# A change to a kernel

A Trainium2 kernel in Tile. Each change is traced through the code before it is run; then its result is given, and at the end why.

## The inputs

From the reference program:

~~~python
D_MODEL = 1024
BATCH = 1
SEQ = 1024
DEPTH = 2
N_MIXERS = 2
N_A = (DEPTH + N_MIXERS - 1) // N_MIXERS
N_B = DEPTH // N_MIXERS
RWKV_HEAD = 64
RWKV_HEADS = D_MODEL // RWKV_HEAD
D_DECAY_LORA = max(32, int(round(1.8 * D_MODEL ** 0.5 / 32)) * 32)
D_AAA_LORA = max(32, int(round(1.8 * D_MODEL ** 0.5 / 32)) * 32)
D_MV_LORA = max(32, int(round(1.3 * D_MODEL ** 0.5 / 32)) * 32)
D_GATE_LORA = max(32, int(round(0.6 * D_MODEL ** 0.8 / 32)) * 32)
GN_EPS = RWKV_HEAD * 1e-5
ATT_HEADS = 16
ATT_HEAD_DIM = D_MODEL // ATT_HEADS
KV_LATENT = 128
IDX_HEADS = 8
IDX_DIM = 64
TOPK_MAX = 256
TOPK_DIV = 4
Q_BLOCK = 128
DSA_PROJ = ATT_HEADS * ATT_HEAD_DIM + KV_LATENT + IDX_HEADS * IDX_DIM + IDX_DIM + IDX_HEADS
REL_BUCKETS = 32
REL_MAX_DIST = 128
FFN_HIDDEN = -(-8 * D_MODEL // (3 * 256)) * 256
DEEPNORM_ALPHA = (2 * DEPTH) ** 0.25
DEEPNORM_BETA = (8 * DEPTH) ** -0.25
LN_EPS = 1e-5
kernel_name = 'hybrid_rwkv7_dsa_deepnorm_adaln'
~~~

The reference program's inputs, by name, type and shape:

~~~text
x: float32 [1, 1024, 1024]
c: float32 [1, 1024]
ada_w: float32 [2, 1024, 6144]
ada_b: float32 [2, 6144]
ln_g: float32 [2, 2, 1024]
ln_b: float32 [2, 2, 1024]
ffn_w_in: float32 [2, 1024, 5632]
ffn_w_out: float32 [2, 2816, 1024]
rwkv_mu: float32 [1, 6, 1024]
rwkv_w_rkv: float32 [1, 3, 1024, 1024]
rwkv_w0: float32 [1, 1024]
rwkv_w1: float32 [1, 1024, 64]
rwkv_w2: float32 [1, 64, 1024]
rwkv_a0: float32 [1, 1024]
rwkv_a1: float32 [1, 1024, 64]
rwkv_a2: float32 [1, 64, 1024]
rwkv_v0: float32 [0, 1024]
rwkv_v1: float32 [0, 1024, 32]
rwkv_v2: float32 [0, 32, 1024]
rwkv_g1: float32 [1, 1024, 160]
rwkv_g2: float32 [1, 160, 1024]
rwkv_k_k: float32 [1, 1024]
rwkv_k_a: float32 [1, 1024]
rwkv_r_k: float32 [1, 16, 64]
rwkv_lnx_g: float32 [1, 1024]
rwkv_lnx_b: float32 [1, 1024]
rwkv_w_out: float32 [1, 1024, 1024]
dsa_w_in: float32 [1, 1024, 1736]
dsa_kv_norm: float32 [1, 128]
dsa_w_uk: float32 [1, 16, 64, 128]
dsa_w_uv: float32 [1, 16, 128, 64]
dsa_w_out: float32 [1, 1024, 1024]
rel_bias: float32 [32, 16]
~~~

## The kernel

This version passes the check below. Parts that the changes do not touch are left out, as marked.

~~~python
import math
from contextlib import ExitStack
import numpy as np
import concourse.bass as bass
import concourse.tile as tile
from concourse import mybir
from concourse._compat import with_exitstack
F32 = mybir.dt.float32
F32R = mybir.dt.float32r
BF16 = mybir.dt.bfloat16
I32 = mybir.dt.int32
I16 = mybir.dt.int16
AF = mybir.ActivationFunctionType
OP = mybir.AluOpType
AX = mybir.AxisListType
PSUM = bass.MemoryType.PSUM
P = 128
T = 1024
D = 1024
KT = D // P
HN = 512
NTT = HN // P
FH = 2816
FT = FH // P
LAG = 2
KAPPA = math.exp(-0.5)
ALPHA = 4.0 ** 0.25
LN_EPS = 1e-5
GN_EPS = 64e-5
RMS_EPS = 1e-6
NEG = -1.0e30
LOWEST = -3.0e38
TOPK = 256
C_ID, C_CEN, C_M, C_M64, C_RST, C_CS, C_CN, C_BLK, C_E4 = 0, 128, 256, 512, 576, 640, 768, 896, 1024
C_ALL = 1025
def constants():
    a = np.zeros((P, C_ALL), np.float32)
    p = np.arange(P)
    a[:, C_ID:C_ID + P] = np.eye(P)
    a[:, C_CEN:C_CEN + P] = np.eye(P) - (p[:, None] // 64 == p[None, :] // 64) / 64.0
    s, t = p % 64, np.arange(64)
    for e in range(2):
        krow = (p // 64) != e
        a[:, C_M + e * 64:C_M + e * 64 + 64] = (s[:, None] < t[None, :]) & krow[:, None]
        a[:, C_M + 128 + e * 64:C_M + 192 + e * 64] = s[:, None] <= t[None, :]
    a[:, C_M64:C_M64 + 64] = s[:, None] > t[None, :]
    a[:, C_RST:C_RST + 64] = (t != 0)[None, :]
    a[:, C_CS:C_CS + P] = np.where(p[None, :] <= p[:, None], 0.0, LOWEST)
    a[:, C_CN:C_CN + P] = np.where(p[None, :] <= p[:, None], 0.0, NEG)
    a[:, C_BLK:C_BLK + P] = p[:, None] // 64 == p[None, :] // 64
    a[0:P:32, C_E4] = 1.0
    oh = np.zeros((32, 384), np.float32)
    for i in range(384):
        n = 255 - i
        if 0 <= n <= 127:
            if n < 16:
                bk = n
            else:
                bk = min(31, 16 + int(np.float32(np.log(np.float32(n / 16.0))) / math.log(8.0) * 16))
            oh[bk, i] += 1.0
            oh[31, i] -= 1.0
    return a, oh
def dap(ap, off, dims):
    return bass.AP(tensor=ap.tensor, offset=ap.offset + off, ap=[list(d) for d in dims])
@with_exitstack
def trunk(ctx, tc, a, out):
    nc = tc.nc
    S = ctx.enter_context
    def pool(st, name, bufs=1, space=None, side=None):
        kw = {} if space is None else {"space": space}
        if side:
            kw["side"] = side
        return st.enter_context(tc.tile_pool(name=name, bufs=bufs, reuse_waits="tile", **kw))
    cp = pool(ctx, "const")
    wp = pool(ctx, "w")
    cur = []
    def banks(st, name, **bufs):
        cur.append((pool(st, name, space=PSUM), bufs))
        st.callback(cur.pop)
    def psx(tag):
        p, bufs = cur[-1]
        return p.tile([P, 512], F32, tag=tag, bufs=bufs[tag], name="ps" + tag)
    psg, pst, psu = (lambda: psx("g")), (lambda: psx("t")), (lambda: psx("u"))
    quad = lambda: [psg(), psg(), psg(), psx("x")]
    mm = nc.tensor.matmul
    V = nc.vector
    A = nc.scalar
    G = nc.gpsimd
    dma = nc.sync.dma_start
    def act(o, i, f=AF.Identity, **kw):
        return A.activation(o, i, f, **kw)
    lastv = [None]
    def sub(eng, lo, x, hi):
        i = eng.tensor_tensor(lo, x, hi.bitcast(F32), op=OP.subtract)
        if eng is V:
            lastv[0] = i
    def hilo(hi, lo, x, eng=G):
        V.tensor_scalar(hi, x, 1.0, None, op0=OP.mult)
        sub(eng, lo, x, hi)
    def gmul(o, x, y):
        G.tensor_tensor(o, x, y, op=OP.mult)
    cst = cp.tile([P, C_ALL], F32, name="cst")
    dma(cst, a["cst"])
    ident = cst[:, C_ID:C_ID + P]
    e4 = cst[:, C_E4:C_E4 + 1]
    NV1, NV2 = 104, 112
    vf = cp.tile([P, NV1 + NV2 + 48], F32, name="vf")
    modf = cp.tile([P, 2, 48], F32, name="modf")
    sa = ExitStack()
    banks(sa, "psA", t=2, u=1, g=2, l=3)
    with ExitStack() as st:
        p0 = pool(st, "p0")
        r1 = p0.tile([P, P], F32, name="r1")
        r2 = p0.tile([P, P], F32, name="r2")
        r3 = p0.tile([P, P], F32, name="r3")
        n = 0
        for nm in ("rwkv_mu", "rwkv_w0", "rwkv_a0", "rwkv_k_k", "rwkv_k_a", "rwkv_r_k", "rwkv_lnx_g", "rwkv_lnx_b"):
            k = 48 if nm == "rwkv_mu" else 8
            if nm in ("rwkv_lnx_g", "rwkv_lnx_b"):
                for b in range(2):
                    dma(r1[n:n + k, 64 * b:64 * b + 64], dap(a[nm], P * b, [[256, 4], [64, 2], [1, 64]]))
            else:
                dma(r1[n:n + k, :], dap(a[nm], 0, [[P, k], [1, P]]))
            n += k
        dma(r2[0:32, :], dap(a["ln_g"], 0, [[P, 32], [1, P]]))
        dma(r2[32:64, :], dap(a["ln_b"], 0, [[P, 32], [1, P]]))
        dma(r2[64:112, :], dap(a["ada_b"], 0, [[P, 48], [1, P]]))
        dma(r3[0:48, :], dap(a["ada_b"], 6 * D, [[P, 48], [1, P]]))
        c8 = p0.tile([8, P], F32, name="c8")
        dma(c8, dap(a["c"], 0, [[P, 8], [1, P]]))
        s8 = p0.tile([8, P], F32, name="s8")
        act(s8, c8, AF.Silu)
        pt = pst()
        nc.tensor.transpose(pt[:, 0:NV1], r1[:NV1, :], ident[:NV1, :NV1])
        nc.tensor.transpose(pt[:, NV1:NV1 + NV2], r2[:NV2, :], ident[:NV2, :NV2])
        nc.tensor.transpose(pt[:, NV1 + NV2:NV1 + NV2 + 48], r3[:48, :], ident[:48, :48])
        nc.tensor.transpose(pt[:, 264:272], s8, ident[:8, :8])
        V.tensor_copy(vf, pt[:, 0:264])
        csr = cp.tile([P, 8, 32], F32, name="csr")
        V.tensor_copy(csr, pt[:, 264:272, None].to_broadcast([P, 8, 32]))
    mu = vf[:, 0:48]
    w0, a0, kkv, kav, rkv, lxg, lxb = (vf[:, 48 + 8 * i:56 + 8 * i] for i in range(7))
    lng = lambda l, s: vf[:, NV1 + (2 * l + s) * 8:NV1 + (2 * l + s) * 8 + 8]
    lnb = lambda l, s: vf[:, NV1 + 32 + (2 * l + s) * 8:NV1 + 40 + (2 * l + s) * 8]
    adb = [vf[:, NV1 + 64:NV1 + 112], vf[:, NV1 + 112:NV1 + 160]]
    ommu = cp.tile([P, 48], F32, name="ommu")
    V.tensor_scalar(ommu, mu, -1.0, 1.0, op0=OP.mult, op1=OP.add)
    omka = cp.tile([P, 8], F32, name="omka")
    V.tensor_scalar(omka, kav, -1.0, 1.0, op0=OP.mult, op1=OP.add)
    ones = cp.tile([P, 1], F32, name="ones")
    V.memset(ones, 1.0)
    mhalf = cp.tile([P, 8], F32, name="mhalf")
    V.memset(mhalf, -0.5)
    gne = cp.tile([P, 1], F32, name="gne")
    V.memset(gne, GN_EPS)
    blk = cst[:, C_BLK:C_BLK + P]
    low = [V, V, G]
    def wst():
        return wp.tile([P, 1024], F32, tag="wst", bufs=3, name="wst")
    def split(st, n=1024, step=512):
        hi, lo = [], []
        for c in range(0, n, step):
            m = min(step, n - c)
            h_ = wp.tile([P, 512], F32R, tag="whi", bufs=6, name="whi")
            l_ = wp.tile([P, 512], F32R, tag="wlo", bufs=6, name="wlo")
            A.copy(h_[:, :m], st[:, c:c + m])
            sub(low[0], l_[:, :m], st[:, c:c + m], h_[:, :m])
            low.append(low.pop(0))
            hi.append(h_)
            lo.append(l_)
        return hi, lo
    def wcols(w, off, ld, ncol=P):
        st = wst()
        dma(st[:, :KT * ncol].rearrange("p (k n) -> p k n", n=ncol), dap(w, off, [[ld, P], [P * ld, KT], [1, ncol]]))
        kp = 512 // ncol
        hi, lo = split(st, KT * ncol, kp * ncol)
        v = lambda t: [t[k // kp][:, k % kp * ncol:k % kp * ncol + ncol] for k in range(KT)]
        return v(hi), v(lo)
    def wrows(w, k0, nk, col, ld, perm=False):
        st = wst()
        st3 = st[:, :nk * 512].rearrange("p (k n) -> p k n", n=512)
        if perm:
            for b in range(2):
                dma(st3[64 * b:64 * b + 64], dap(w, (k0 + b) * P * ld + col, [[ld, 64], [64 * ld, 2], [1, 512]]))
        else:
            dma(st3, dap(w, k0 * P * ld + col, [[ld, P], [P * ld, nk], [1, 512]]))
        hi, lo = split(st, nk * 512)
        return hi, lo
    def mm3(o, lh, ll, rh, rl, first, last):
        mm(o, lh, rh, start=first, stop=False)
        mm(o, lh, rl, start=False, stop=False)
        mm(o, ll, rh, start=False, stop=last)
    bank = ["g"]
    def proj_fm(w, off, ld, xhi, xlo, ncol=P, c=slice(0, 512)):
        wh, wl = wcols(w, off, ld, ncol)
        o = psx(bank[0])
        for k in range(KT):
            mm3(o[:ncol, c], wh[k], wl[k], xhi[k][:, c], xlo[k][:, c], k == 0, k == KT - 1)
        return o
    modd = [tc.dram_tile([48, P], F32, name=f"modd{l}") for l in range(2)]
    def ada(l, j0, j1, stage, tmp):
        for j in range(j0, j1):
            o = psx("l")
            for k2 in range(4):
                st = stage()
                dma(st.rearrange("p (k n) -> p k n", n=512),
                    dap(a["ada_w"], l * D * 6 * D + 2 * k2 * P * 6 * D + j * 512, [[6 * D, P], [P * 6 * D, 2], [1, 512]]))
                for i in range(2):
                    k = 2 * k2 + i
                    q = 32 * (k % 4)
                    mm(o[q:q + 32, :], csr[:, k, :], st[:, i * 512:i * 512 + 512], start=k < 4, stop=k >= 4,
                       skip_group_check=True)
                if k2 < 3:
                    yield
            pm = tmp()
            A.copy(pm, o)
            mp = pst()
            for i in range(4):
                mm(mp[:, i:i + 1], pm[:, i * P:(i + 1) * P], e4, start=i == 0, stop=True, skip_group_check=True)
            V.tensor_tensor(modf[:, l, j * 4:j * 4 + 4], mp[:, 0:4], adb[l][:, j * 4:j * 4 + 4], op=OP.add)
            yield
    def take(gen, n=1000):
        for _ in range(n):
            if next(gen, gen) is gen:
                return
    es = [slice(0, 64), slice(64, 128)]
    def weave(ga, na, gb, nb):
        ia = ib = 0
        while ga or gb:
            if ga and (not gb or ia * nb <= ib * na):
                ia += 1
                ga = None if next(ga, ga) is ga else ga
            else:
                ib += 1
                gb = None if next(gb, gb) is gb else gb
# ... lines 236 to 251 left out
    def ada_done(l, tmp):
        pt = pst()
        nc.tensor.transpose(pt[:48, :P], modf[:, l, :], ident)
        r = tmp()[:48, :P]
        V.tensor_copy(r, pt[:48, :P])
        dma(modd[l], r)
    hsc = cp.tile([P, 4, 8], F32, name="hsc")
    hbi = cp.tile([P, 4, 8], F32, name="hbi")
    def hin_vec(l, s):
        i = 2 * l + s
        sh = modf[:, l, 24 * s:24 * s + 8]
        sc = modf[:, l, 24 * s + 8:24 * s + 16]
        if i == 0:
            V.tensor_scalar(hsc[:, 0, :], sc, 1.0, None, op0=OP.add)
            V.tensor_copy(hbi[:, 0, :], sh)
        else:
            pl, p_s = (i - 1) // 2, (i - 1) % 2
            V.scalar_tensor_tensor(hsc[:, i, :], sc, 1.0, lng(pl, p_s), op0=OP.add, op1=OP.mult)
            V.scalar_tensor_tensor(hbi[:, i, :], sc, 1.0, lnb(pl, p_s), op0=OP.add, op1=OP.mult)
            V.tensor_tensor(hbi[:, i, :], hbi[:, i, :], sh, op=OP.add)
    BW = 384
    bsd = tc.dram_tile([16, P * (BW + 1)], F32, name="bsd")
    def bias_table():
        st = wst()
        rb_, oh_, gr = st[0:32, 0:16], st[0:32, 128:512], st[0:16, 512:896]
        dma(rb_, a["rel_bias"])
        dma(oh_, a["onehot"])
        o = pst()
        mm(o[:16, 0:BW], rb_, oh_, start=True, stop=True)
        V.tensor_copy(gr, o[:16, 0:BW])
        dma(bsd.rearrange("h (q i) -> h q i", i=BW + 1)[:, :, 0:BW], gr[:, None, :].to_broadcast([16, P, BW]))
    with ExitStack() as st:
        ta = pool(st, "ada0")
        take(ada(0, 0, 4, lambda: ta.tile([P, D], F32, tag="ast", bufs=12, name="ast"),
                 lambda: ta.tile([P, 512], F32, tag="pm", bufs=2, name="pm")))
    hin_vec(0, 0)
    zd = [[tc.dram_tile([HN, D], F32, name=f"z{i}_{h}") for h in range(2)] for i in range(3)]
    bkd = [tc.dram_tile([P, KT, 2, HN], F32, name=f"bkd{h}") for h in range(2)]
    vad = [tc.dram_tile([P, 3, KT, HN], F32, name=f"var{h}") for h in range(2)]
    nsd = [tc.dram_tile([KT, P, HN], F32, name=f"nsd{h}") for h in range(2)]
    tsd = [tc.dram_tile([128, 64, 64], F32, name=f"tsd{h}") for h in range(2)]
    t1d = [tc.dram_tile([128, 32, 32], F32, name=f"t1d{h}") for h in range(2)]
    sgd = [tc.dram_tile([160, HN], F32, name=f"sgd{h}") for h in range(2)]
    bod = [tc.dram_tile([P, KT, HN], F32, name=f"bod{h}") for h in range(2)]
    g2d = tc.dram_tile([160, D], F32, name="g2d")
    for e in range(2):
        for b in range(2):
            dma(dap(g2d, e * P + b * 64, [[D, 160], [256, 4], [1, 64]]), dap(a["rwkv_g2"], e * 64 + b * P, [[D, 160], [256, 4], [1, 64]]))
    f1 = cp.tile([P, KT, 16], F32, name="f1")
    f2 = cp.tile([P, KT, 16], F32, name="f2")
    hcar = cp.tile([P, KT], F32, name="hcar")
    def ptile(p1, tag="tmp", bufs=7):
        return p1.tile([P, HN], F32, tag=tag, bufs=bufs, name=tag)
    def mixer(hf, p1, h):
        def mix(m, ft):
            t = ptile(p1)
            act(t, h[ft][:, 1:513], scale=ommu[:, m * 8 + ft:m * 8 + ft + 1])
            V.scalar_tensor_tensor(t, h[ft][:, 0:512], mu[:, m * 8 + ft:m * 8 + ft + 1], t, op0=OP.mult, op1=OP.add)
            return t
        return mix
    def rwkv_head(hf, p1, res):
        h = [p1.tile([P, 513], F32, tag="h", bufs=8, name="h") for _ in range(KT)]
        for ft in range(KT):
            if hf == 0:
                V.memset(h[ft][:, 0:1], 0.0)
            else:
                V.tensor_copy(h[ft][:, 0:1], hcar[:, ft:ft + 1])
        for tt in range(NTT):
            xt = wst()
            dma(xt, a["x"][0, hf * HN + tt * P:hf * HN + tt * P + P, :])
            for q in range(2):
                pt = pst()
                for i in range(4):
                    ft = q * 4 + i
                    nc.tensor.transpose(pt[:, i * P:(i + 1) * P], xt[:, ft * P:(ft + 1) * P], ident)
                for i in range(4):
                    ft = q * 4 + i
                    ho, hi_ = h[ft][:, 1 + tt * P:1 + (tt + 1) * P], pt[:, i * P:(i + 1) * P]
                    if q == 0:
                        act(ho, hi_, scale=hsc[:, 0, ft:ft + 1], bias=hbi[:, 0, ft:ft + 1])
                    else:
                        V.tensor_scalar(ho, hi_, hsc[:, 0, ft:ft + 1], hbi[:, 0, ft:ft + 1], op0=OP.mult, op1=OP.add)
            yield
        if hf == 0:
            for ft in range(KT):
                V.tensor_copy(hcar[:, ft:ft + 1], h[ft][:, 512:513])
        mix = mixer(hf, p1, h)
        lr = lambda: p1.tile([P, 1024], F32, tag="lr", bufs=2, name="lr")
        wa = lr().rearrange("p (k n) -> p k n", n=128)
        dma(wa[:, :, 0:64], dap(a["rwkv_w1"], 0, [[64, P], [64 * P, KT], [1, 64]]))
        dma(wa[:, :, 64:128], dap(a["rwkv_a1"], 0, [[64, P], [64 * P, KT], [1, 64]]))
        ga = lr().rearrange("p (k n) -> p k n", n=128)
        dma(ga, dap(a["rwkv_g1"], 0, [[160, P], [160 * P, KT], [1, 128]]))
        gb_ = p1.tile([P, KT, 32], F32, tag="lr2", name="lr2")
        dma(gb_, dap(a["rwkv_g1"], 128, [[160, P], [160 * P, KT], [1, 32]]))
        pa, pg, pg2 = psx("l"), psx("l"), psx("l")
        for ft in range(KT):
            f, l = ft == 0, ft == KT - 1
            xw, xa, xg = mix(3, ft), mix(4, ft), mix(5, ft)
            mm(pa[0:64, :], wa[:, ft, 0:64], xw, start=f, stop=l, skip_group_check=True)
            mm(pa[64:128, :], wa[:, ft, 64:128], xa, start=f, stop=l, skip_group_check=True)
            mm(pg, ga[:, ft, :], xg, start=f, stop=l)
            mm(pg2[:32, :], gb_[:, ft, :], xg, start=f, stop=l)
            if ft % 2 == 1:
                yield
        tw = ptile(p1, "tw", 1)
        act(tw[0:64, :], pa[0:64, :], AF.Tanh)
        A.copy(tw[64:128, :], pa[64:128, :])
        for src, r0, n in ((pg, 0, 128), (pg2, 128, 32)):
            t = ptile(p1)
            act(t[:n, :], src[:n, :], AF.Sigmoid)
            dma(sgd[hf][r0:r0 + n, :], t[:n, :])
        w2 = lr()
        dma(w2[0:64, :], a["rwkv_w2"][0])
        dma(w2[64:128, :], a["rwkv_a2"][0])
        res += [h, tw, w2]
        yield
    def rwkv_proj(hf, p1, head, between, betweenv):
        tmp = lambda tag="tmp", bufs=7: ptile(p1, tag, bufs)
        h, tw, w2 = head
        mix = mixer(hf, p1, h)
        def mix2(m):
            hi, lo = [], []
            for ft in range(KT):
                t = mix(m, ft)
                hi.append(p1.tile([P, HN], F32R, tag="xs", bufs=20, name="xs"))
                lo.append(p1.tile([P, HN], F32R, tag="xs", bufs=20, name="xs"))
                hilo(hi[ft], lo[ft], t, V if ft % 3 == 2 else G)
            return hi, lo
        dd, av = [], []
        rstb = cst[:, None, C_RST:C_RST + 64].to_broadcast([P, 8, 64])
        rst = tmp("rst", 1)
        V.tensor_copy(rst.rearrange("p (c t) -> p c t", t=64), rstb)
        def low_rank_out():
            for ft in range(KT):
                o = psg()
                mm(o, w2[0:64, ft * P:(ft + 1) * P], tw[0:64, :], start=True, stop=True)
                sg = tmp()
                act(sg, o, AF.Sigmoid, bias=w0[:, ft:ft + 1])
                o = psg()
                mm(o, w2[64:128, ft * P:(ft + 1) * P], tw[64:128, :], start=True, stop=True)
                av.append(p1.tile([P, HN], F32, tag="ak", bufs=16, name="av"))
                act(av[ft], o, AF.Sigmoid, bias=a0[:, ft:ft + 1])
                cs = tmp()
                V.tensor_tensor_scan(cs, rst, sg, 0.0, op0=OP.mult, op1=OP.add)
                c3 = cs.rearrange("p (c t) -> p c t", t=64)
                d = p1.tile([P, 8, 65], F32, tag="d", bufs=8, name="d")
                V.tensor_tensor(d[:, :, 1:65], c3, c3[:, :, 31:32].to_broadcast([P, 8, 64]), op=OP.subtract)
                V.tensor_scalar(d[:, :, 0], c3[:, :, 31], -1.0, None, op0=OP.mult)
                dd.append(d)
        def spill(arr, t):
            if arr in "bk":
                for e in range(2):
                    dma(bkd[hf][64 * e:64 * e + 64, spill.ft, "bk".index(arr) ^ e, :], t[64 * e:64 * e + 64, :])
            else:
                dma(vad[hf][:, "var".index(arr), spill.ft, :], t)
        v3 = lambda t: t.rearrange("p (c t) -> p c t", t=64)
        xh, xl = mix2(1)
        low_rank_out()
        kt, rn = [], []
        def k_rest(ft):
            spill.ft = ft
            kkn = rn[ft]
            act(kkn, kkn, AF.Ln)
            act(kkn, kkn, AF.Exp, scale=-0.5)
            em = p1.tile([P, 8, 65], F32, tag="em", bufs=2, name="em")
            act(em, dd[ft], AF.Exp, scale=KAPPA)
            act(dd[ft], dd[ft], AF.Exp, scale=-KAPPA)
            V.tensor_copy(f1[:, ft, hf * 8:hf * 8 + 8], dd[ft][:, :, 64])
            V.tensor_copy(f2[:, ft, hf * 8:hf * 8 + 8], em[:, :, 0])
            V.scalar_tensor_tensor(kkn, kt[ft], kkv[:, ft:ft + 1], kkn, op0=OP.mult, op1=OP.mult)
            at = tmp("sp", 4)
            V.scalar_tensor_tensor(v3(at), v3(kkn), -1.0, dd[ft][:, :, 0:64], op0=OP.mult, op1=OP.mult)
            spill("a", at)
            V.tensor_tensor(kkn, kkn, av[ft], op=OP.mult)
            bt = tmp("sp", 4)
            V.tensor_tensor(v3(bt), v3(kkn), em[:, :, 1:65], op=OP.mult)
            spill("b", bt)
            G.tensor_scalar(av[ft], av[ft], kav[:, ft:ft + 1], omka[:, ft:ft + 1], op0=OP.mult, op1=OP.add)
            gmul(kt[ft], kt[ft], av[ft])
            k2 = tmp("sp", 4)
            gmul(v3(k2), v3(kt[ft]), em[:, :, 1:65])
            spill("k", k2)
            en = tmp("en", 2)
            for e in range(2):
                r0 = 64 * e
                o = pst()
                for c in range(8):
                    mm(o[r0:r0 + 64, c * 64:c * 64 + 64], at[r0:r0 + 64, c * 64:c * 64 + 64],
                       bt[r0:r0 + 64, c * 64:c * 64 + 64], start=c == 0, stop=True, skip_group_check=True)
                V.tensor_tensor(v3(en)[r0:r0 + 64], v3(o)[r0:r0 + 64],
                                cst[r0:r0 + 64, None, C_M64:C_M64 + 64].to_broadcast([64, 8, 64]), op=OP.mult)
            dma(nsd[hf][ft], en)
        for ft in range(KT):
            o = proj_fm(a["rwkv_w_rkv"], D * D + ft * P, D, xh, xl)
            kt.append(p1.tile([P, HN], F32, tag="ak", bufs=16, name="kt"))
            A.copy(kt[ft], o)
            sq = tmp()
            act(sq, o, AF.Square, scale=kkv[:, ft:ft + 1])
            o = psu()
            mm(o, blk, sq, start=True, stop=True)
            rn.append(tmp())
            V.tensor_scalar(rn[ft], o, 1e-24, None, op0=OP.max)
            between(ft)
            if ft >= LAG:
                k_rest(ft - LAG)
        for ft in range(KT - LAG, KT):
            k_rest(ft)
        xh, xl = mix2(2)
        for ft in range(KT):
            o = proj_fm(a["rwkv_w_rkv"], 2 * D * D + ft * P, D, xh, xl)
            vt = tmp("sp", 4)
            A.copy(vt, o)
            spill.ft = ft
            spill("v", vt)
            betweenv(ft)
        xh, xl = mix2(0)
        for ft in range(KT):
            spill.ft = ft
            vt = tmp()
            dma(vt, vad[hf][:, 0, ft, :])
            o = proj_fm(a["rwkv_w_rkv"], ft * P, D, xh, xl)
            rt = tmp("sp", 4)
            V.tensor_tensor(v3(rt), v3(o), dd[ft][:, :, 1:65], op=OP.mult)
            spill("r", rt)
            rk = tmp()
            V.scalar_tensor_tensor(rk, o, rkv[:, ft:ft + 1], kt[ft], op0=OP.mult, op1=OP.mult)
            o = psu()
            mm(o, blk, rk, start=True, stop=True)
            V.tensor_tensor(vt, vt, o, op=OP.mult)
            for e in range(2):
                dma(bod[hf][64 * (ft % 2):64 * (ft % 2) + 64, ft // 2 * 2 + e, :], vt[64 * e:64 * e + 64, :])
            between(8 + ft)
        between(16)
    def tinv_dve(hf, tp):
        for b in range(2):
            n_ = tp.tile([P, 32, 32], F32, tag="tn", name="tn")
            x_ = tp.tile([P, 32, 32], F32, tag="tx", name="tx")
            for c in range(8):
                dma(n_[16 * c:16 * c + 16], dap(nsd[hf], b * (32 * HN + 32) + c * 64, [[64 * HN, 16], [HN, 32], [1, 32]]))
            V.memset(x_, 0.0)
            V.memset(x_.rearrange("p a b -> p (a b)")[:, 0:1024:33], 1.0)
            for s in range(31):
                m = 31 - s
                t_ = tp.tile([P, 256], F32, tag="tt", bufs=1, name="tt")
                tv = t_[:, :m * (s + 1)].rearrange("p (t j) -> p t j", j=s + 1)
                V.tensor_tensor(tv, n_[:, s + 1:32, s, None].to_broadcast([P, m, s + 1]),
                                x_[:, s, None, 0:s + 1].to_broadcast([P, m, s + 1]), op=OP.mult)
                V.tensor_tensor(x_[:, s + 1:32, 0:s + 1], x_[:, s + 1:32, 0:s + 1], tv, op=OP.add)
                yield
            if b == 0:
                dma(t1d[hf], x_)
            xt = tp.tile([P, 32, 32], F32, tag="tn", name="tn")
            V.tensor_copy(xt, x_.rearrange("p t j -> p j t"))
            dma(dap(tsd[hf], b * (32 * 64 + 32), [[4096, P], [64, 32], [1, 32]]), xt)
            yield
    def tinv_merge(hf, g, tp):
        n1, t1, t2 = (tp.tile([P, 8, 32], F32, tag=f"m{i}", name=f"m{i}") for i in range(3))
        qs = [slice(32 * q, 32 * q + 32) for q in range(4)]
        for q in range(4):
            uq = g * 32 + q * 8
            dma(n1[qs[q]], dap(nsd[hf], (uq % 16 * 64 + 32) * HN + uq // 16 * 64, [[HN, 32], [64 * HN, 8], [1, 32]]))
            dma(t1[qs[q]], dap(t1d[hf], uq * 1024, [[32, 32], [1024, 8], [1, 32]]))
            dma(t2[qs[q]], dap(tsd[hf], uq * 4096 + 32 * 64 + 32, [[64, 32], [4096, 8], [1, 32]]))
        for lh in (n1, t1):
            r_ = tp.tile([P, 8, 32], F32, tag="mr", bufs=2, name="mr")
            for q in range(4):
                o = pst()
                for u in range(8):
                    mm(o[qs[q], u * 32:u * 32 + 32], lh[qs[q], u, :], t2[qs[q], u, :], start=True, stop=True)
                A.copy(r_[qs[q]].rearrange("p a b -> p (a b)"), o[qs[q], :256])
            t2 = r_
        for q in range(4):
            dma(dap(tsd[hf], (g * 32 + q * 8) * 4096 + 32, [[64, 32], [4096, 8], [1, 32]]), r_[qs[q]])
    with ExitStack() as st:
        zp = pool(st, "zp")
        zz = zp.tile([P, 1024], F32, name="zz")
        V.memset(zz, 0.0)
        for hf in range(2):
            dma(dap(tsd[hf], 32 * 64, [[4096, P], [64, 32], [1, 32]]), zz.rearrange("p (a b) -> p a b", b=32))
    with ExitStack() as st:
        tpA = pool(st, "tinvA")
        p1 = pool(st, "proj")
        heads = [[], []]
        hg = [rwkv_head(hf, p1, heads[hf]) for hf in range(2)]
        ti = [tinv_dve(hf, tpA) for hf in range(2)]
        tmp_ = lambda: ptile(p1)
        ad = ada(0, 4, 12, wst, tmp_)
        def betweenv(i):
            take(ti[1], 4)
            if i % 2:
                tinv_merge(0, i // 2, tpA)
        def between0(i):
            if i == 0:
                bias_table()
            if i < 8:
                take(ad, 2)
            if 8 <= i < 16:
                take(hg[1], 1)
        def between1(i):
            if i < 8:
                take(ti[0], 9)
                take(ad, 2)
            elif i == 8:
                take(ad)
                ada_done(0, tmp_)
                hin_vec(0, 1)
            elif i < 16:
                take(ti[1], 9)
            else:
                take(ti[1])
        take(hg[0])
        rwkv_proj(0, p1, heads[0], between0, lambda i: take(ti[0], 0))
        take(hg[1])
        low[:] = [V, G]
        rwkv_proj(1, p1, heads[1], between1, betweenv)
    sa.close()
    low[:] = [V, V, G]
    sb = ExitStack()
    banks(sb, "psB", t=2, u=2, g=2, o=2)
    gbp = pool(ctx, "gb")
    def ln_tiles(l, s, big):
        g = gbp.tile([P, D], F32, tag="G", name="G")
        dma(g, dap(modd[l], (24 * s + 16) * P, [[0, P], [1, D]]))
        if 2 * l + s == 0:
            return g, None, None
        i = 2 * l + s - 1
        lg, lb = big(), big()
        dma(lg, dap(a["ln_g"], i * D, [[0, P], [1, D]]))
        dma(lb, dap(a["ln_b"], i * D, [[0, P], [1, D]]))
        V.tensor_scalar(lg, lg, ALPHA, None, op0=OP.mult)
        V.tensor_scalar(lb, lb, ALPHA, None, op0=OP.mult)
        return g, lg, lb
    def resid(l, s, hf, tt, lnt, r=None):
        held = r is not None
        if not held:
            r = rp[0].tile([P, D], F32, tag="R", bufs=2 if l + s == 0 else 4, name="R")
        i = 2 * l + s
        if i == 0:
            dma(r, a["x"][0, hf * HN + tt * P:hf * HN + tt * P + P, :])
            V.tensor_scalar(r, r, ALPHA, None, op0=OP.mult)
        else:
            if not held:
                dma(r, zd[i - 1][hf][tt * P:tt * P + P, :])
            G.tensor_tensor(r, r, lnt[1], op=OP.mult)
            G.tensor_tensor(r, r, lnt[2], op=OP.add)
        return r
    def evac_y(r, o, n, lnt, tp):
        t = tp()
        V.scalar_tensor_tensor(t, lnt[0][:, n * 512:n * 512 + 512], 1.0, o, op0=OP.add, op1=OP.mult)
        V.tensor_tensor(r[:, n * 512:n * 512 + 512], r[:, n * 512:n * 512 + 512], t, op=OP.add)
    def layernorm(l, s, hf, tt, r, tp):
        st6 = tp.tile([P, 2, 6], F32, tag="st6", bufs=2, name="st6")
        for n in range(2):
            V.bn_stats(st6[:, n, :], r[:, n * 512:n * 512 + 512])
        mv = tp.tile([P, 4], F32, tag="mv", bufs=2, name="mv")
        V.bn_aggr(mv[:, 0:2], st6)
        V.tensor_scalar(mv[:, 1:2], mv[:, 1:2], LN_EPS, None, op0=OP.add)
        G.tensor_tensor(mv[:, 2:3], mv[:, 1:2], mhalf[:, 0:1], op=OP.pow)
        V.scalar_tensor_tensor(mv[:, 3:4], mv[:, 0:1], -1.0, mv[:, 2:3], op0=OP.mult, op1=OP.mult)
        act(r, r, scale=mv[:, 2:3], bias=mv[:, 3:4])
        i = 2 * l + s
        if i == 2:
            pass
        elif i < 3:
            dma(zd[i][hf][tt * P:tt * P + P, :], r)
        else:
            V.tensor_tensor(r, r, fin[0], op=OP.mult)
            V.tensor_tensor(r, r, fin[1], op=OP.add)
            dma(out[0, hf * HN + tt * P:hf * HN + tt * P + P, :], r)
    fin = []
    def out_pair(w, l, s, hf, q, xh, xl, c, lnt, rr, tp, bk, perm=False):
        c = [slice(c + i * P, c + i * P + P) for i in range(2)]
        for n in range(2):
            o = [psx(b) for b in bk[n]]
            for k2 in range(KT // 2):
                wh, wl = wrows(w, 2 * k2, 2, n * 512, D, perm)
                for i in range(2):
                    for j in range(2):
                        k = 2 * k2 + j
                        mm3(o[i], xh[k][:, c[i]], xl[k][:, c[i]], wh[j], wl[j], k == 0, k == KT - 1)
                yield
            for i in range(2):
                evac_y(rr[2 * q + i], o[i], n, lnt, lambda: tp.tile([P, 512], F32, tag="yt", bufs=2, name="yt"))
        for i in range(2):
            layernorm(l, s, hf, 2 * q + i, rr[2 * q + i], tp)
        yield
    def hint():
        return hp.tile([P, HN], F32R, tag="hin", bufs=16, name="hin")
    def big():
        return bp.tile([P, D], F32, tag="z4", bufs=8, name="z4")
    def hin_prep(i, hf, zt=None):
        if zt is None:
            zt = []
            for tt in range(NTT):
                zt.append(big())
                dma(zt[tt], zd[i - 1][hf][tt * P:tt * P + P, :])
        hi, lo = [], []
        for ft in range(KT):
            pt = pst()
            for tt in range(NTT):
                nc.tensor.transpose(pt[:, tt * P:tt * P + P], zt[tt][:, ft * P:ft * P + P], ident)
            t = bp.tile([P, HN], F32, tag="hf32", bufs=2, name="hf32")
            hi.append(hint())
            lo.append(hint())
            act(hi[ft], pt, scale=hsc[:, i, ft:ft + 1], bias=hbi[:, i, ft:ft + 1])
            V.tensor_scalar(t, pt, hsc[:, i, ft:ft + 1], hbi[:, i, ft:ft + 1], op0=OP.mult, op1=OP.add)
            V.tensor_tensor(lo[ft], t, hi[ft].bitcast(F32), op=OP.subtract)
        return hi, lo
    def hin_pair(i, q, zt, hi, lo):
        for f0 in range(0, KT, 2):
            pt = pst()
            for f in range(2):
                for j in range(2):
                    nc.tensor.transpose(pt[:, (2 * f + j) * P:(2 * f + j + 1) * P], zt[2 * q + j][:, (f0 + f) * P:(f0 + f + 1) * P], ident)
            for f in range(2):
                ft, c, o = f0 + f, slice(q * 256, q * 256 + 256), pt[:, f * 256:f * 256 + 256]
                t = bp.tile([P, HN], F32, tag="hf32", bufs=2, name="hf32")[:, 0:256]
                act(hi[ft][:, c], o, scale=hsc[:, i, ft:ft + 1], bias=hbi[:, i, ft:ft + 1])
                V.tensor_scalar(t, o, hsc[:, i, ft:ft + 1], hbi[:, i, ft:ft + 1], op0=OP.mult, op1=OP.add)
                V.tensor_tensor(lo[ft][:, c], t, hi[ft][:, c].bitcast(F32), op=OP.subtract)
    with ExitStack() as st:
        p2 = pool(st, "heads", side="right")
        sc = ExitStack()
        pc = pool(sc, "core")
        rp = [p2]
        yq_tile = lambda: p2.tile([P, KT, 256], F32, tag="yq", bufs=2, name="yq")
        yqs = {0: yq_tile()}
        ct = [(pc.tile([P, KT, 2, 64], F32, name=f"ctbk{i}"), pc.tile([P, KT, 64], F32, name=f"ctv{i}"),
               pc.tile([P, 2, KT, 2, 64], F32, name=f"ctar{i}")) for i in range(2)]
        ttp = [pc.tile([P, KT, 2, 64], F32, name=f"ttp{i}") for i in range(2)]
        uv = [pc.tile([P, 2, KT, 64], F32, name=f"uv{i}") for i in range(2)]
        for i in range(2):
            V.memset(ct[i][2][64:128, :, :, 0, :], 0.0)
            V.memset(ct[i][2][0:64, :, :, 1, :], 0.0)
            G.memset(ttp[i], 0.0)
            G.memset(uv[i], 0.0)
        s_cur = pc.tile([P, KT, 64], F32, tag="S", bufs=2, name="S")
        V.memset(s_cur, 0.0)
        mask2 = cst[:, None, C_M:C_M + 256].to_broadcast([P, 2, 256])
        def load_chunk(hf, c):
            (cbk, cv, car), tt_ = ct[c % 2], ttp[c % 2]
            t = slice(c * 64, c * 64 + 64)
            fl = lambda v: v.rearrange("p a f t -> p (a f) t")
            dma(fl(cbk), fl(bkd[hf][:, :, :, t]))
            dma(cv, vad[hf][:, 0, :, t])
            for e in range(2):
                dma(fl(car[64 * e:64 * e + 64, :, :, e, :]), fl(vad[hf][64 * e:64 * e + 64, 1:3, :, t]))
            for e in range(2):
                last = dma(tt_[64 * e:64 * e + 64, :, e, :], dap(tsd[hf], (c * 16 + e) * 4096, [[64, 64], [2 * 4096, KT], [1, 64]]))
            return last
        def pre_chunk(hf, c):
            (cbk, cv, car), w_ = ct[c % 2], uv[c % 2]
            g1 = []
            for p in range(0, KT, 2):
                o = psg()
                for i in range(2):
                    for e in range(2):
                        mm(o.rearrange("p (i x e t) -> p i x e t", i=2, x=2, e=2)[:, i, :, e, :],
                           cbk[:, p + i].rearrange("p a t -> p (a t)"), car[:, :, p + i, e, :], start=True, stop=True)
                g = pc.tile([P, 2, 256], F32, tag="g1", bufs=8, name="g1")
                V.tensor_tensor(g, o.rearrange("p (a x) -> p a x", x=256), mask2, op=OP.mult)
                g1.append(g)
            bk = []
            for p in range(0, KT, 4):
                o = pst()
                for i in range(4):
                    nc.tensor.transpose(o[:, i * P:i * P + P], cbk[:, p + i].rearrange("p a t -> p (a t)"), ident)
                b = pc.tile([P, 4, 2, 64], F32, tag="bk", bufs=4, name="bk")
                A.copy(b.rearrange("p a e j -> p (a e j)"), o)
                bk.append(b)
            o = pst()
            for p in range(KT):
                for e in range(2):
                    r0 = 64 * (1 - e)
# ... lines 727 to 732 left out
        def chain_chunk(hf, c, g1, bk, yq, state):
# ... lines 734 to 744 left out
            zs = pc.tile([P, KT, 64], F32, tag="zs", bufs=2, name="zs")
# ... lines 746 to 753 left out
            if gc < 15:
# ... lines 755 to 758 left out
                s_new = pc.tile([P, KT, 64], F32, tag="S", bufs=2, name="S")
                fac = pc.tile([P, KT], F32, tag="fac", bufs=2, name="fac")
# ... lines 761 to 773 left out
        def norm(o, y3):
            sq = p2.tile([P, KT, 64], F32, tag="sq", bufs=1, name="sq")
            act(sq.rearrange("p a i -> p (a i)"), o, AF.Square)
            rv = p2.tile([P, KT], F32, tag="rv", bufs=2, name="rv")
# ... lines 778 to 780 left out
            yn = p2.tile([P, KT, 64], F32, tag="yn", bufs=1, name="yn")
# ... lines 782 to 786 left out
        def post_q(hf, q, yq, oh, ol):
            t0 = q * 256
            sg = p2.tile([P, 256], F32, tag="sg", bufs=2, name="sg")
            sg2 = p2.tile([32, 256], F32, tag="sg2", bufs=1, name="sg2")
# ... lines 791 to 796 left out
            for ft in range(KT):
                if ft % 2 == 0:
                    bo = p2.tile([P, 2, 256], F32, tag="bo", bufs=3, name="bo")
# ... lines 800 to 803 left out
                r2 = p2.tile([P, 256], F32, tag="r2", bufs=2, name="r2")
                V.scalar_tensor_tensor(r2, yq[:, ft, :], lxg[:, ft:ft + 1], bo[:, ft % 2, :], op0=OP.mult, op1=OP.add)
                V.scalar_tensor_tensor(r2, r2, lxb[:, ft:ft + 1], o, op0=OP.add, op1=OP.mult)
                oh.append(p2.tile([P, 256], F32R, tag="oq", bufs=16, name="oq"))
                ol.append(p2.tile([P, 256], F32R, tag="oq", bufs=16, name="oq"))
# ... lines 809 to 812 left out
        def tail(hf, q, yq):
            oh, ol = [], []
            yield from post_q(hf, q, yq, oh, ol)
            if q == 0:
                lnt[hf] = ln_tiles(0, 0, None)
            rr = {2 * q + i: resid(0, 0, hf, 2 * q + i, lnt[hf]) for i in range(2)}
            yield from out_pair(a["rwkv_w_out"], 0, 0, hf, q, oh, ol, 0, lnt[hf], rr, p2, ("oo", "oo"), True)
# ... lines 820 to 822 left out
        def back(n=1, keep=0):
            with tc.issue_after(gate[0].ins):
                for _ in range(n):
                    while len(bg) > keep and next(bg[0], bg) is bg:
                        bg.pop(0)
# ... lines 828 to 831 left out
        for gc in range(17):
# ... lines 833 to 841 left out
            if gc == 16:
# ... lines 843 to 846 left out
                zt = [rz.tile([P, D], F32, tag="R", bufs=4, name="R") for _ in range(NTT)]
# ... lines 848 to 868 left out
    FG = ((0, 8), (8, 15), (15, 22))
    NPAIR = 5
    def ffn(l, hfs, zt, step=lambda gate: None, x=None, pairs=False):
        with ExitStack() as st:
            tp = pool(st, f"ffn{l}{hfs[0]}")
            yt = lambda: tp.tile([P, 512], F32, tag="yt", bufs=2, name="yt")
            win, wo = a["ffn_w_in"], a["ffn_w_out"]
            bi, bo_ = l * D * 2 * FH, l * FH * D
            def gate_up(j, c, h_, l_):
                og = proj_fm(win, bi + j * P, 2 * FH, *x, c=c)
                sl = tp.tile([P, HN], F32, tag="sl", bufs=2, name="sl")
                act(sl[:, c], og[:, c], AF.Silu)
                ou = proj_fm(win, bi + FH + j * P, 2 * FH, *x, c=c)
                V.tensor_tensor(sl[:, c], sl[:, c], ou[:, c], op=OP.mult)
                hilo(h_[:, c], l_[:, c], sl[:, c], V)
            for hf in hfs:
                for g, (j0, j1) in enumerate(FG):
                    hh, hl = [], []
                    hid = lambda: tp.tile([P, HN], F32R, tag="hid", bufs=16, name="hid")
# ... lines 888 to 940 left out
    LDW = 1736
# ... lines 942 to 945 left out
    with kw:
        ak = pool(kw, "attkeep")
        ckvh = ak.tile([P, 8, P], F32R, name="ckvh")
        ckvl = ak.tile([P, 8, P], F32R, name="ckvl")
        ckh = ak.tile([P, T], F32R, name="ckh")
        ckl = ak.tile([P, T], F32R, name="ckl")
        msk = {}
        for b in range(2, 8):
            msk[b] = ak.tile([P, (b + 1) * P], F32, name=f"sc{b}")
        msk[0] = cst[:, C_CN:C_CN + P]
        msk[1] = ak.tile([P, 256], F32, name="mk1")
        V.memset(msk[1][:, 0:128], 0.0)
        V.tensor_copy(msk[1][:, 128:256], cst[:, C_CN:C_CN + P])
        EV = (9, 3)
        def dsa_proj(hf, tp, kih, kil, kvn, step):
            xh, xl = hin_prep(2, hf)
            dt = lambda: tp.tile([P, HN], F32, tag="dt", bufs=3, name="dt")
# ... lines 963 to 969 left out
            wt = tp.tile([P, HN], F32, tag="wt", name="wt")
# ... lines 971 to 974 left out
            wix = tp.tile([P, 32], F32, tag="wix", bufs=2, name="wix")
            V.tensor_copy(wix, pt[:, 0:32])
            qi = []
            for i in range(4):
                o = proj_fm(win, 1152 + i * P, LDW, xh, xl)
                h_ = tp.tile([P, HN], F32R, tag="qi", bufs=8, name="qi")
                l_ = tp.tile([P, HN], F32R, tag="qi", bufs=8, name="qi")
# ... lines 982 to 984 left out
            def latent():
# ... lines 986 to 991 left out
                st_ = tp.tile([P, 12], F32, tag="rms", bufs=2, name="rms")
                jk = tp.tile([P, P], F32, tag="jk", bufs=2, name="jk")
# ... lines 994 to 1009 left out
            def query(ft):
                o = proj_fm(win, ft * P, LDW, xh, xl)
                t = dt()
                A.copy(t, o)
                dma(qd[hf][ft], t)
                step(t)
# ... lines 1016 to 1018 left out
            for b in range(hf * 4, hf * 4 + 4):
# ... lines 1020 to 1024 left out
                for h in range(8):
# ... lines 1026 to 1030 left out
                    for s0, s1 in zip(cut, cut[1:]):
                        o = psg()
                        mm3(o[:, :s1 - s0], qh, ql, kih[r0:r0 + 64, s0:s1], kil[r0:r0 + 64, s0:s1], True, True)
                        rl = tp.tile([P, 512], F32, tag="rl", bufs=3, name="rl")
# ... lines 1035 to 1047 left out
        def topk(hf):
            bl = [b for b in range(hf * 4, hf * 4 + 4) if b >= 2]
            n = len(bl)
            key, fl, cd, gi = (ak.tile([P, n], I32, tag=f"{nm}{hf}", name=nm) for nm in ("key", "fl", "cd", "gi"))
            ct_ = ak.tile([P, n], F32, tag=f"ct{hf}", name="ct_")
# ... lines 1053 to 1069 left out
            def count(src):
                for i, b in enumerate(bl):
                    w = (b + 1) * P
                    V.tensor_scalar(jb[:, :w], src[i], cf[:, i:i + 1], 0.0, op0=OP.is_ge, op1=OP.add, accum_out=ct_[:, i:i + 1])
# ... lines 1074 to 1107 left out
        def hook(gen, per=1, first=True):
            if first:
                next(gen)
            def step(gate):
                with tc.issue_after(lastv[0].ins):
                    take(gen, per)
            return step
        def attention(hf):
            with ExitStack() as st:
# ... lines 1117 to 1119 left out
                def load_q(p):
                    q = tp.tile([P, HN], F32, tag="at", bufs=1, name="at")
                    dma(q, qd[hf][p])
                    qh = tp.tile([P, HN], F32R, tag="qh", bufs=2, name="qh")
                    ql = tp.tile([P, HN], F32R, tag="ql", bufs=2, name="ql")
                    hilo(qh, ql, q)
                    return qh, ql
                def finish(p, rb, oT):
                    rbf = rb.rearrange("p a b -> p (a b)")
                    V.tensor_tensor(rbf, rbf, oT, op=OP.mult)
                    oh.append(hint())
                    ol.append(hint())
                    hilo(oh[p], ol[p], rbf)
                q_, end = load_q(0), None
                for p in range(KT):
                    qh, ql = q_
                    uk = tp.tile([P, P], F32, tag="uk", bufs=1, name="uk")
                    dma(uk, dap(a["dsa_w_uk"], p * P * P, [[P, P], [1, P]]))
                    ukh = tp.tile([P, P], F32R, tag="ukh", bufs=2, name="ukh")
                    ukl = tp.tile([P, P], F32R, tag="ukl", bufs=2, name="ukl")
                    A.copy(ukh, uk)
                    V.tensor_tensor(ukl, uk, ukh.bitcast(F32), op=OP.subtract)
                    uvw = tp.tile([P, 2, 64], F32, tag="uvw", bufs=2, name="uvw")
                    dma(uvw, dap(a["dsa_w_uv"], 2 * p * P * 64, [[64, P], [P * 64, 2], [1, 64]]))
                    bias = tp.tile([P, 2, 256], F32, tag="bias", bufs=2, name="bias")
                    dma(bias, dap(bsd, 2 * p * P * (BW + 1) + 127, [[BW, P], [P * (BW + 1), 2], [1, 256]]))
                    sm = tp.tile([P, 16], F32, tag="sm", bufs=2, name="sm")
                    for e in range(2):
# ... lines 1148 to 1152 left out
                        lh = tp.tile([P, HN], F32R, tag="lh", bufs=2, name="lh")
                        ll = tp.tile([P, HN], F32R, tag="ll", bufs=2, name="ll")
# ... lines 1155 to 1157 left out
                        for bi in range(4):
# ... lines 1159 to 1162 left out
                            mb = tp.tile([P, 256], F32, tag="mb", bufs=3, name="mb")
                            G.tensor_tensor(mb[:, 256 - w:], msk[b][:, n - w:n], bias[:, e, 256 - w:], op=OP.add)
                            lg = big()
                            mx = tp.tile([P, 4], F32, tag="mx", bufs=8, name="mx")
# ... lines 1167 to 1184 left out
                        for s in range(nb[3]):
# ... lines 1186 to 1189 left out
                            ph = tp.tile([P, 512], F32R, tag="ph", bufs=2, name="ph")
                            pl = tp.tile([P, 512], F32R, tag="pl", bufs=2, name="pl")
# ... lines 1192 to 1203 left out
                        ols = tp.tile([P, HN], F32, tag="ols", bufs=1, name="ols")
# ... lines 1205 to 1209 left out
                    rc = tp.tile([8, P], F32, tag="rc", bufs=1, name="rc")
                    V.tensor_copy(rc, pt[:8, :P])
                    dma(rcd[hf][p], rc)
                    rb = tp.tile([P, 4, P], F32, tag="rb", name="rb")
# ... lines 1214 to 1217 left out
            with ExitStack() as st:
# ... lines 1219 to 1221 left out
                for q in range(2):
                    take(out_pair(a["dsa_w_out"], 1, 0, hf, q, oh, ol, q * 256, lnt, rr, tp, ("gg", "gx")))
                return rr, (oh, ol)
        with ExitStack() as st:
            tp = pool(st, "dsaproj")
            kvn = tp.tile([P, P], F32, name="kvn")
            dma(kvn, dap(a["dsa_kv_norm"], 0, [[0, P], [1, P]]))
            kih = tp.tile([P, T], F32R, name="kih")
            kil = tp.tile([P, T], F32R, name="kil")
# ... lines 1231 to 1246 left out
_INS = ['x', 'c', 'ada_w', 'ada_b', 'ln_g', 'ln_b', 'ffn_w_in', 'ffn_w_out', 'rwkv_mu', 'rwkv_w_rkv', 'rwkv_w0', 'rwkv_w1',
        'rwkv_w2', 'rwkv_a0', 'rwkv_a1', 'rwkv_a2', 'rwkv_g1', 'rwkv_g2', 'rwkv_k_k', 'rwkv_k_a', 'rwkv_r_k', 'rwkv_lnx_g',
        'rwkv_lnx_b', 'rwkv_w_out', 'dsa_w_in', 'dsa_kv_norm', 'dsa_w_uk', 'dsa_w_uv', 'dsa_w_out', 'rel_bias']
def kernel(**inputs):
# ... lines 1251 to 1259 left out
    for name, v in arrays.items():
        named[f"in_{name}_dram"] = v
        args[name] = nc.dram_tensor(f"in_{name}_dram", v.shape, mybir.dt.from_np(v.dtype), kind="ExternalInput").ap()
    out = nc.dram_tensor("out_0_dram", (1, T, D), F32, kind="ExternalOutput").ap()
# ... lines 1264 to 1268 left out
~~~

## The check

Each version is built for the chip and then run in the instruction-level simulator with its race detector on. The run must end, and the outputs must be finite and agree with the reference within bounds. A version can fail by a data race, a semaphore race, a deadlock, NaN or inf, wrong values, a read of memory that it has not written, or a refusal by the build. The simulator fills memory that was never written with NaN and refuses most reads of bytes that still belong to an earlier tile. Tile gives a tile its slot at its first write; tiles of one tag take their slots in the order in which the code first writes them, while other ready work may be reordered; a deadlock over slots is found when the kernel is built. The race detector takes semaphore waits and drains, with what follows from them, as order. Queue order serves between TensorE's matmuls and transposes, except in the row-tile case below; on another engine it does not order a compute instruction's write after an earlier compute instruction's read, whatever the distance. It also counts as data races, when nothing orders them, two engines on one PSUM bank and 32-partition quadrant, reads included; two matmuls from different row tiles of one tiling mode into one bank and quadrant; and two Pool instructions in which different Q7 cores both read or both write the same 16 partitions, the cores being counted from each operand's start partition. A wait on an engine's compute instruction covers its earlier compute instructions. Most reads of SBUF or PSUM bytes last written under another tensor's name are refused, padding included.

## Change 1, to the kernel above

~~~diff
--- before.py
+++ after.py
@@ -22,7 +22,7 @@
 NTT = HN // P
 FH = 2816
 FT = FH // P
-LAG = 2
+LAG = 4
 KAPPA = math.exp(-0.5)
 ALPHA = 4.0 ** 0.25
 LN_EPS = 1e-5
@@ -455,11 +455,11 @@
             between(ft)
             if ft >= LAG:
                 k_rest(ft - LAG)
-        for ft in range(KT - LAG, KT):
-            k_rest(ft)
         xh, xl = mix2(2)
         for ft in range(KT):
             o = proj_fm(a["rwkv_w_rkv"], 2 * D * D + ft * P, D, xh, xl)
+            if ft < LAG:
+                k_rest(KT - LAG + ft)
             vt = tmp("sp", 4)
             A.copy(vt, o)
             spill.ft = ft
~~~

### Trace

1. The diff, in order.
   - Hunk 1: `LAG = 2` becomes `LAG = 4`. This touches the distance between `rn.append(tmp())` and `k_rest`, so tag "tmp" (7 slots), and the trip counts around it.
   - Hunk 2a: the loop `for ft in range(KT - LAG, KT): k_rest(ft)` before `mix2(2)` goes.
   - Hunk 2b: `if ft < LAG: k_rest(KT - LAG + ft)` enters the v loop after `proj_fm`. This touches tags "sp", "en", "em", "t" banks, `spill.ft`, and the DRAM tiles `bkd`, `vad`, `nsd`.

2. Which `k_rest` calls run? In the k loop, ft=4 calls k_rest(0), ft=5 calls 1, ft=6 calls 2 and ft=7 calls 3. In the v loop, ft=0 calls 4, ft=1 calls 5, ft=2 calls 6, ft=3 calls 7, and ft=4..7 call none. Each index occurs once.

3. Does tag "tmp" run out of its 7 slots? At k trip 4, `sq` is written while rn[0..3] are held: 5 live. Then rn[4] gives 5 held once `sq` has been read by the `blk` matmul. `between(4)` may add one `pm`: 6. At trip 7, rn[3..7] plus `pm` is again 6. Under `mix2(2)`, rn[4..7] are held and each `t` is released by its `hilo`: 4 held leaves 3. In code order the live count stays below 7, given slots taken from a free pool.

4. Do the other tags hold? "sp" has 4 slots: `at`, `bt`, `k2` and then `vt`, each drained by its own reads and spill, none of which waits on a later tile. "ak" still holds 8 `av` and 8 `kt`. "xs" has 20: `mix2(2)` takes the 4 spare slots, and the rest wait for k projections that precede it. The `g` bank from `proj_fm` stays live across `k_rest`, which takes only `pst()` banks, so no circle forms there.

5. Is `spill.ft` left wrong? `k_rest` sets it to 4..7, then `spill.ft = ft` is executed before `spill("v", vt)`. The v slices land at `vad[hf][:, 0, ft, :]` as before. The r loop reads `dd[ft]` and `kt[ft]` after k_rest(7), which came in v trip 3, so both hold their final values.

6. `k_rest` also writes `nsd`: `dma(nsd[hf][ft], en)`. Its readers are `tinv_dve` and `tinv_merge`. For hf=0, the v-loop hook is `lambda i: take(ti[0], 0)`. `range(0)` makes no `next` call, so ti[0] has not started. It starts in `between1(0)`, after all eight `nsd[0]` slices. `tinv_merge(0, ...)` also reads only half 0. Half 0 is sound.

7. For hf=1 the hook is `betweenv`, whose first line is `take(ti[1], 4)`. Has ti[1] started earlier? `between1` touches ti[1] only for i ≥ 8, which is the later r loop. So `betweenv(0)` makes the first `next`, and it runs the generator's opening lines:
   `dma(n_[16 * c:16 * c + 16], dap(nsd[hf], b * (32 * HN + 32) + c * 64, [[64 * HN, 16], [HN, 32], [1, 32]]))`, for c=0..7 with b=0.

8. Which rows does that read? `nsd[1]` is [8, 128, 512], so slice ft starts at element ft·65536. The outer dim steps 64·512 = 32768 elements, 16 times: h=0..15 covers every ft, two heads each. h=10 starts at 327680 = 5·65536, the start of slice 5. Each c therefore reads six heads (h=10..15) from slices 5, 6 and 7.

9. What has been written by then? At v trip 0 of hf=1, k_rest(0..3) came from the k loop and k_rest(4) just before. Slices 0..4 are written. Slices 5, 6 and 7 are written only by k_rest(5), (6), (7) in v trips 1, 2 and 3, after `betweenv(0)` in code order. `nsd[1]` is its own `dram_tile`, and no other line writes it. In the old text all eight calls preceded the v loop, so this read had its producers.

10. Can scheduling repair it? Tile derives dependencies from traced order. The reads precede the writes of slices 5..7, so the edges run from read to later write. That keeps a data race away and fixes the order with the read first. The loaded `n_` partitions 16c+10..16c+15 hold unwritten DRAM contents.

11. Does the value matter? `V.tensor_tensor(tv, n_[:, s + 1:32, s, None]...)` multiplies it at s=0 and adds it into `x_`, which goes to `t1d[1]` and `tsd[1]`. The NaN fill would propagate there, so the data is consumed and not overwritten. The b=1 load comes after 32 `next` calls in total; at 4 per v trip, `betweenv(0..7)` makes exactly those 32, so that load falls later and finds all slices.

12. Weighing. Tag pressure closes by the live count, and `spill.ft` closes by its reassignment. The `nsd[1]` load is certain on every schedule: three of eight slices are read before any instruction writes them. The first event is that read of never-written memory. NaN in the inverse is its consequence, should the read itself be let through. The forecast is a failure as an uninitialised read.

Verdict before the run: it reads memory that it has not written, or goes out of bounds (chance of passing: 3 in 100).

### Result

The version produced NaN or inf.

~~~text
NonfiniteError: nsd1_235 has 6144 nan elements, 37.5%
~~~

## Trying a fix

Steps 7 to 9 found it: `nsd1_235` is `nsd[1]`. Each load takes 16 heads of 32 by 32, 16384 elements; six unwritten heads give 6144, or 37.5%. The first `next` on `ti[1]` must follow k_rest(7), in v trip LAG - 1.

~~~diff
--- before.py
+++ after.py
@@ -539,5 +539,6 @@
         ad = ada(0, 4, 12, wst, tmp_)
         def betweenv(i):
-            take(ti[1], 4)
+            if i >= LAG - 1:
+                take(ti[1], 4)
             if i % 2:
                 tinv_merge(0, i // 2, tpA)
~~~

`betweenv(3)` now starts `ti[1]` after k_rest(7), so all eight slices have producers. The v loop makes 20 of 64 steps, trips 9 to 15 of the r loop allow 63 more, and `between1(16)` drains the rest. The tags `tn`, `tx` and `tt` keep their order, and `tinv_merge(0, ...)` is unchanged. A race or slot trouble hidden by the early stop is the remaining, small risk. Chance of passing: 91 in 100.

The patched version passed the check.

The pass confirms that starting `ti[1]` after k_rest(7) cures the fault and that no slot trouble or race was hidden behind it; the patched version was not run on a chip. `LAG = 4` and the moved `k_rest` calls stay. Given up is the chance for `ti[1]` to overlap v trips 0 to 2: 12 of its steps move to the r loop. By the code, holding the first advance back to any later trip would also serve. The forecast's "trips 9 to 15 of the r loop" are the hook calls `between1(9)` to `between1(15)`, in r trips ft=1 to 7. They use up `ti[1]` by `between1(13)`, so `between1(16)` has nothing left to drain.

## Why change 1 failed

The rule comes from the code: a load from a DRAM tile must be traced after the writers of every element it reads, and a generator's loads are traced at the `next` that issues each load. Before the change, the loop `for ft in range(KT - LAG, KT)` finished every slice ahead of the v loop. A chip would be harmed by the code's order too: those heads' inverses would come from stale DRAM, perhaps finite (not run).

The trace in hindsight. The cause was right, and steps 7 to 9 decided it.

Step 12, "The forecast is a failure as an uninitialised read", missed how it is reported: the message is a `NonfiniteError` that names the DRAM tile and counts the elements of one load's source. The NaN fill was reported at the read itself and not in the inverse, where that step placed the NaN.

Step 4's "none of which waits on a later tile" is false: the matmul that reads `at` also reads `bt`, a later tile of tag "sp", and in code order it comes after `k2` as well. The four slots hold all three, so no deadlock follows. Step 11's 32 calls recount correctly for the failing version, the b=1 load being call 33. In the patched version the v loop makes 20 calls, and call 33 falls in `between1(10)`, which is r trip ft=2.

The tag counts of steps 3 and 4 fit the patched version, which keeps `LAG = 4` and passes.

To carry over. When a change moves producer calls into a later loop, find every read that is now traced before one of them, those in generators and hooks included. For a generator, locate the `next` that issues each load, and map the strided load onto the slices written by then.
